# A change to a kernel

A Trainium2 kernel in raw Bass. Each change is traced through the code before it is run; then its result is given, and at the end why.

## The inputs

From the reference program:

~~~python
D_MODEL = 2048
BATCH = 1
SEQ = 512
DEPTH = 1
PLE_DIM = 256
MLA_HEADS = 8
QK_NOPE = 128
QK_ROPE = 64
V_HEAD = 128
Q_LORA = 512
KV_LORA = 256
ROPE_THETA = 10000.0
Q_BLOCK = 128
SGU_GROUPS = 8
SGU_GROUP_DIM = 128
CHUNK = 128
MLA_WIDTH = MLA_HEADS * V_HEAD
SGU_WIDTH = SGU_GROUPS * SGU_GROUP_DIM
MIX_WIDTH = MLA_WIDTH + SGU_WIDTH
OFF_CKV = Q_LORA
OFF_KR = Q_LORA + KV_LORA
OFF_U = OFF_KR + QK_ROPE
OFF_V = OFF_U + SGU_WIDTH
IN_COLS = OFF_V + SGU_WIDTH
PEER_HEADS = 8
PEER_KEYS = 128
PEER_QDIM = 256
PEER_TOPK = 16
N_EXPERTS = PEER_KEYS * PEER_KEYS
EPS = 1e-6
kernel_name = "hymba_mla_sgu_peer_ple_block"
_drawn_inputs = setup_inputs
def setup_inputs(seed: int = 0) -> dict:
    key = jax.random.key(seed)
    ks = iter(jax.random.split(key, 40))
    def nrm(shape, scale):
        return jax.random.normal(next(ks), shape, dtype=jnp.float32) * scale
    def gain(shape):
        return 1.0 + nrm(shape, 0.02)
    L = DEPTH
    x = nrm((BATCH, SEQ, D_MODEL), 1.0)
    p = nrm((DEPTH, BATCH, SEQ, PLE_DIM), 1.0)
    positions = (jax.random.randint(next(ks), (BATCH, 1), 0, 4096, dtype=jnp.int32)
                 + jnp.arange(SEQ, dtype=jnp.int32)[None, :])
    return {
        "x": x,
        "p": p,
        "positions": positions,
        "g_mix": gain((L, D_MODEL)),
        "w_in": nrm((L, D_MODEL, IN_COLS), D_MODEL ** -0.5),
        "g_cq": gain((L, Q_LORA)),
        "w_uq": nrm((L, Q_LORA, MLA_HEADS * (QK_NOPE + QK_ROPE)), Q_LORA ** -0.5),
        "g_ckv": gain((L, KV_LORA)),
        "w_ukv": nrm((L, KV_LORA, MLA_HEADS * (QK_NOPE + V_HEAD)), KV_LORA ** -0.5),
        "g_ln_sgu": gain((L, SGU_GROUPS, SGU_GROUP_DIM)),
        "b_ln_sgu": nrm((L, SGU_GROUPS, SGU_GROUP_DIM), 0.02),
        "w_sgu": nrm((L, SGU_GROUPS, CHUNK, CHUNK), CHUNK ** -0.5),
        "b_sgu": gain((L, SGU_GROUPS, CHUNK)),
        "g_out_attn": gain((L, MLA_WIDTH)),
        "g_out_sgu": gain((L, SGU_WIDTH)),
        "w_out": nrm((L, MIX_WIDTH, D_MODEL), MIX_WIDTH ** -0.5),
        "g_ffn": gain((L, D_MODEL)),
        "w_peer_q": nrm((L, D_MODEL, PEER_HEADS * PEER_QDIM), D_MODEL ** -0.5),
        "peer_k1": nrm((L, PEER_HEADS, PEER_KEYS, PEER_QDIM // 2), (PEER_QDIM // 2) ** -0.5),
        "peer_k2": nrm((L, PEER_HEADS, PEER_KEYS, PEER_QDIM // 2), (PEER_QDIM // 2) ** -0.5),
        "peer_u": nrm((L, N_EXPERTS, D_MODEL), D_MODEL ** -0.5),
        "peer_v": nrm((L, N_EXPERTS, D_MODEL), PEER_HEADS ** -0.5),
        "g_ple": gain((L, D_MODEL)),
        "w_ple_gate": nrm((L, D_MODEL, D_MODEL), D_MODEL ** -0.5),
        "w_ple_proj": nrm((L, PLE_DIM, D_MODEL), PLE_DIM ** -0.5),
        "g_final": gain((D_MODEL,)),
    }
def setup_inputs(seed=0):
    import zlib
    import numpy as np
    out = dict(_drawn_inputs(seed))
    spreads = {}
    factors = {'g_cq': 3.633,
     'g_ckv': 2.765,
     'g_ln_sgu': 23.554,
     'b_ln_sgu': 25.01,
     'b_sgu': 16.718,
     'g_out_attn': 10.805,
     'g_out_sgu': 11.006,
     'g_ffn': 10.756,
     'g_ple': 64.0,
     'g_final': 7.494}
    for name, (base, spread) in spreads.items():
        noise = np.random.default_rng([zlib.crc32(name.encode()), seed]).standard_normal(out[name].shape)
        drawn = base * np.exp(spread * noise) if base else spread * noise
        out[name] = __import__('jax').numpy.asarray(drawn.astype(out[name].dtype))
    for name, factor in factors.items():
        out[name] = (out[name] * factor).astype(out[name].dtype)
    return out
~~~

## The kernel

This version passes the check below. Parts that the changes do not touch are left out, as marked.

~~~python
import math
import concourse.bass as bass
from concourse import mybir
from contextlib import ExitStack, contextmanager
P = 128
T = 512
NT = T // P
D = 2048
KD = D // P
HEADS = 8
ROPE_D = 64
QL, KVL = 512, 256
KQ, KKV = QL // P, KVL // P
# ... lines 14 to 16 left out
EPS = 1e-6
GROUP = 4
# ... lines 19 to 30 left out
def two_pi_parts():
    parts, left = [], 2 * PI
    for _ in range(3):
        scale = 2.0 ** (8 - math.frexp(left)[1])
        parts.append(math.floor(left * scale) / scale)
        left -= parts[-1]
    return parts + [left]
# ... lines 38 to 44 stand in the diff
for _name, _marks in STREAM:
    S0[_name] = _n
    for _m in _marks:
        CUM[_n] = CUM[_n - 1] + _m
        _n += 1
NSLOTS = _n
GAINS = {}
_c = 0
for _name, _k in (("mix", KD), ("ffn", KD), ("ple", KD), ("final", KD), ("attn", 8), ("sgu", 8), ("cq", KQ), ("ckv", KKV)):
# ... lines 54 to 56 left out
class Steps:
    def __init__(self, eng, sem):
        self.eng, self.sem, self.base, self.k = eng, sem, 0, 0
    def did(self, ins):
        ins.then_inc(self.sem, 1)
        self.k += 1
    def settle(self):
        self.eng.wait_ge(self.sem, self.base + self.k)
# ... lines 65 to 72 left out
def trunk_layer(nc, a, stream, out, gates_dram, pre_dram):
    F, R, U32, I32 = mybir.dt.float32, mybir.dt.float32r, mybir.dt.uint32, mybir.dt.int32
# ... lines 75 to 79 left out
    def at(name, shape, dt, offset):
        return nc.alloc_sbuf_tensor_at(name, [P] + shape, dt, offset=base + offset)
    H0, A0, RING0, W0, M0, C0 = 0, 32 * KB, 96 * KB, 144 * KB, 176 * KB, 192 * KB
    hT = at("hT", [KD, T], F, H0)
# ... lines 84 to 90 left out
    aH = at("aH", [KD, T], R, A0)
    aL = at("aL", [KD, T], R, A0 + 32 * KB)
# ... lines 93 to 98 left out
    wH = [at(f"wH{i}", [2048], R, RING0 + (16 + 8 * i) * KB) for i in range(2)]
    wL = [at(f"wL{i}", [2048], R, RING0 + (32 + 8 * i) * KB) for i in range(2)]
    mixT = at("mixT", [KD, T], F, W0)
# ... lines 102 to 105 left out
    keys = at("keys", [HEADS, 2, KEYS], F, W0 + 8 * KB)
    gstage = [at(f"gstage{i}", [KEYS, TB], F, W0 + 16 * KB * i) for i in range(2)]
    actH = [at(f"actH{i}", [GROUP, T], R, W0 + 16 * KB * i) for i in range(2)]
    actL = [at(f"actL{i}", [GROUP, T], R, W0 + 16 * KB * i + 8 * KB) for i in range(2)]
    projT = at("projT", [KD, T], F, W0)
    sgu_rows = at("sgu_rows", [3, 8, P], F, M0)
    wsT = at("wsT", [8, P], F, M0 + 12 * KB)
    cosT = at("cosT", [T], F, M0 + 4 * KB)
# ... lines 114 to 119 stand in the diff
    match = at("match", [NT, TOPK, TOPK], F, M0)
    cand = at("cand", [NT, 256], F, M0 + 4 * KB)
    cand_rest = at("cand_rest", [NT, 256], F, M0 + 8 * KB)
    top = at("top", [2, NT, TOPK], F, M0 + 12 * KB)
    top_at = at("top_at", [2, NT, TOPK], U32, M0 + 12 * KB + 512)
    top_atf = at("top_atf", [2, NT, TOPK], F, M0 + 13 * KB)
    best = at("best", [NT, TOPK], F, M0 + 13 * KB + 512)
    best_at = at("best_at", [NT, TOPK], U32, M0 + 13 * KB + 768)
    best_k = at("best_k", [2, NT, TOPK], U32, M0 + 14 * KB)
    best_kf = at("best_kf", [2, NT, TOPK], F, M0 + 14 * KB + 512)
    gate_e = at("gate_e", [NT, TOPK], F, M0 + 15 * KB)
# ... lines 131 to 139 left out
    tmp = [at(f"tmp{i}", [T], F, C0 + 2 * KB * i) for i in range(2)]
    sq = [at(f"sq{i}", [T], F, C0 + (4 + 2 * i) * KB) for i in range(2)]
    route = at("route", [3, NT, P], F, C0)
    ssum = at("ssum", [T], F, C0 + 8 * KB)
    ut = [at(f"ut{i}", [T], F, C0 + (6 + 2 * i) * KB) for i in range(2)]
    rstd = at("rstd", [T], F, C0 + 10 * KB)
    ident = at("ident", [P], F, C0 + 12 * KB)
# ... lines 147 to 149 left out
    ones = at("ones", [P], F, C0 + 14 * KB)
# ... lines 151 to 156 left out
    rtok = at("rtok", [NT], F, C0 + 14 * KB + 1408)
    ctx = ExitStack()
    with ctx:
        ps = ctx.enter_context(nc.psum_tensor("ps", [P, 8, 512], F))
        def sem(name):
            return ctx.enter_context(nc.semaphore(name))
# ... lines 163 to 166 left out
        hi_ready, lo_ready, tile_done = sem("hi_ready"), sem("lo_ready"), sem("tile_done")
# ... lines 168 to 170 left out
        sq_ready, sq_added, sum_done, mean_ready, root_ready, rstd_ready = (
            sem("sq_ready"), sem("sq_added"), sem("sum_done"), sem("mean_ready"), sem("root_ready"), sem("rstd_ready"))
# ... lines 173 to 188 left out
        g_scaled = sem("g_scaled")
        keys_loaded = sem("keys_loaded")
        pq_copied, ps_done, tops_done, gate_sub, gate_exp, routed = (
            sem("pq_copied"), sem("ps_done"), sem("tops_done"), sem("gate_sub"), sem("gate_exp"), sem("routed"))
        hkT_done, hk_ready = sem("hkT_done"), sem("hk_ready")
        onehot_ready, gquad_done, gquad_copied = sem("onehot_ready"), sem("gquad_done"), sem("gquad_copied")
        gates_stored = [sem(f"gates_stored{i}") for i in range(2)]
        gates_loaded = [sem(f"gates_loaded{i}") for i in range(2)]
        gelu_done, act_gated, act_whi, act_wlo, h_acc = (
# ... lines 198 to 203 stand in the diff
            return {"cq": rstdL, "ckv": rstdL, "sgu": rstdB}.get(name, rstd)
        def gain(name, k):
            return gains[:, GAINS[name] + k:GAINS[name] + k + 1]
        N_SQ = {}
        _at = 0
# ... lines 209 to 215 stand in the diff
            N_SC[name] = _at
            _at += k
        @block.sync
        def _(sp):
            def load(n, src, parity):
                sp.wait_ge(lo_ready, n - 1)
                sp.dma_start(raw[parity][:, :], src).then_inc(raw_loaded[parity], 16)
            sp.dma_start(gains[:, :], a["gains"]).then_inc(gains_loaded, 16)
            sp.dma_start(raw[0][:, :], stream["v"][0, :, :]).then_inc(raw_loaded[0], 16)
            for i in range(8):
                sp.dma_start(hT[:, 2 * i:2 * i + 2, :], a["x"][:, 2 * i:2 * i + 2, :]).then_inc(x_loaded[i], 16)
                if i == 1:
                    sp.dma_start(raw[1][:, :], stream["v"][1, :, :]).then_inc(raw_loaded[1], 16)
# ... lines 229 to 235 left out
            def store_chunk(c, b):
                sp.wait_ge(gelu_done, c + 1)
                sp.dma_start(pre_dram[c, :, :], ut[b][:, :]).then_inc(pre_stored[b], 16)
# ... lines 239 to 250 left out
            def store_gates(t, b):
                sp.wait_ge(gquad_copied, 8 * t + 8)
                sp.dma_start(gates_dram[t, :, :, :], gstage[b][:, :, :]).then_inc(gates_stored[b], 16)
# ... lines 254 to 256 left out
            def load_chunk(c, b):
                if isinstance(c, int) and c < GROUP:
                    sp.wait_ge(pre_stored[b], (c - b) * 8 + 16)
                if not (isinstance(c, int) and c < 2):
                    sp.wait_ge(act_wlo, c - 1)
                sp.dma_start(tmp[b][:, :], pre_dram[c, :, :]).then_inc(pre_loaded[b], 16)
# ... lines 263 to 274 left out
            for c in range(GATES_AT + 1 + BEATS, NPRE + 2):
# ... lines 276 to 280 left out
                if c == GATES_AT + 2 + BEATS:
                    for b in range(2):
                        sp.wait_ge(gates_stored[b], 16 * (NTB // 2))
# ... lines 284 to 290 left out
            def load_prepared(g, b, first=False, last=False):
                for j in range(GROUP):
# ... lines 293 to 295 left out
                    if j == 0 and not first:
                        sp.wait_ge(act_gated, GROUP * (g - 1))
                        load_gates(g, b)
                    load_chunk(GROUP * g + j, j % 2)
            for b in range(2):
                sp.wait_ge(pre_stored[b], 16 * (NPRE // 2))
# ... lines 302 to 308 left out
            def load_group(g, b):
                for j in range(GROUP):
                    n = s0 + 8 * (g - PRE_GROUPS) + 2 * j
                    load(n, stream["pu"][GROUP * g + j, :, :], 0)
                    if j == 0:
                        sp.wait_ge(act_gated, GROUP * (g - 1))
                        load_gates(g, b)
                    load(n + 1, stream["pv"][GROUP * (g - 1) + j, :, :], 1)
            with sp.Fori(0, (NGROUPS - PRE_GROUPS) // 2) as i:
                for b in range(2):
                    load_group(2 * i + PRE_GROUPS + b, b)
            sp.wait_ge(act_gated, GROUP * (NGROUPS - 1))
            sp.dma_start(pRaw[:, :, :], a["p"]).then_inc(p_loaded, 16)
            for j in range(GROUP):
                load(S0["proj"] - GROUP + j, stream["pv"][GROUP * (NGROUPS - 1) + j, :, :], j % 2)
            for j in range(2):
                load(S0["proj"] + j, stream["proj"][j, :, :], j)
# ... lines 326 to 334 stand in the diff
            for dst, src in ((ident[:, :], a["consts"][:, 0:128]), (iota[:, :], a["consts"][:, 128:256])):
                pool.dma_start(dst, src).then_inc(consts_loaded, 16)
            pool.dma_start(wsT[:, :, :], a["ws"]).then_inc(rows_loaded, 16)
            pool.dma_start(sgu_rows[:, :, :, :].rearrange("p a b c -> p (a b c)"),
                           a["rows"].partition_broadcast(P)).then_inc(rows_loaded, 16)
            nc.gpsimd.memset(ones[:, :], 1.0).then_inc(consts_ready, 1)
            nc.gpsimd.memset(rstd[:, 0:P], 0.0).then_inc(pool_step, 1)
            pool.wait_ge(pool_step, 1)
            nc.gpsimd.affine_select(out=rstd[:, 0:P], in_=rstd[:, 0:P], compare_op=ALU.is_ge, fill=-1e30,
# ... lines 344 to 347 left out
            pool.wait_ge(act_lo, KD)
            pool.wait_ge(sq_ready, KD)
# ... lines 350 to 355 left out
            pool.wait_ge(act_lo, N_SC["sgu"])
            for i in range(4):
                pool.dma_start(hT[:, 4 * i:4 * i + 4, :], a["x"][:, 4 * i:4 * i + 4, :]).then_inc(x_again, 16)
            pool.wait_ge(act_lo, N_SC["ffn"])
            pool.dma_start(keys[:, :, :, :], a["keys"]).then_inc(keys_loaded, 16)
        @block.scalar
        def _(act):
            A = nc.scalar.activation
            def hi(n, parity, used):
                act.wait_ge(raw_loaded[parity], (n - parity) * 8 + 16)
                if not (isinstance(used, int) and used <= 0):
                    act.wait_ge(tile_done, used)
                A(wH[parity][:, :], raw[parity][:, :], ACT.Copy).then_inc(hi_ready, 1)
            def square(name, k, src):
                n = N_SQ[name] + k
                if not (isinstance(n, int) and n < 2):
                    act.wait_ge(sq_added, n - 1)
                A(sq[k0(k) % 2][:, :], src, ACT.Square).then_inc(sq_ready, 1)
            def root(name):
# ... lines 375 to 380 stand in the diff
                    A(dst[:, k, :], tmp[j % 2][:, :], ACT.Copy).then_inc(act_hi, 1)
            def gain_hi(name, k):
                A(aH[:, k, :], hT[:, k, :], ACT.Copy, scale=gain(name, k)).then_inc(act_hi, 1)
            def k0(k):
                return k if isinstance(k, int) else 0
            act.wait_ge(gains_loaded, 16)
            hi(0, 0, 0)
            for k in range(KD):
                if k % 2 == 0:
                    act.wait_ge(x_loaded[k // 2], 16)
                gain_hi("mix", k)
# ... lines 392 to 394 left out
                if k == 5:
# ... lines 396 to 398 left out
                    A(causalR[:, :], rstd[:, 0:P], ACT.Copy).then_inc(consts_ready, 1)
            hi(2, 0, CUM[0])
            root("mix")
            for cb in range(2):
# ... lines 403 to 406 left out
                for tt in range(NT):
                    act.wait_ge(tile_done, 7 * cb + 4 + tt)
                    A(vtok[:, tt, cb * 512:cb * 512 + 512], ps[:, tt, :], ACT.Gelu_apprx_tanh,
                      scale=rtok[:, tt:tt + 1]).then_inc(v_gelu, 1)
            for j in range(7):
                n = S0["c"] + j
                hi(n + 1, (n + 1) % 2, CUM[n - 1])
                if j % 2 == 0:
                    act.wait_ge(ln_var, j // 2 + 1)
                    A(ln_rstd[:, :], ln_rstd[:, :], ACT.Sqrt).then_inc(ln_std, 1)
# ... lines 417 to 419 left out
            for m in range(8):
# ... lines 421 to 430 left out
                if m == 5:
                    act.wait_ge(angle_ready, 1)
                    A(cosT[:, :], cosT[:, :], ACT.Sin).then_inc(trig_ready, 1)
# ... lines 434 to 442 left out
                A(u, u, ACT.Gelu_apprx_tanh).then_inc(u_gelu, 1)
            for s in range(3):
                n = S0["uq"] + s
                hi(n + 1, (n + 1) % 2, CUM[n - 1])
                if s == 0:
                    for k in range(KKV):
                        A(ckvH[:, k, :], cT[:, KQ + k, :], ACT.Copy).then_inc(act_hi, 1)
                for m in range(4):
# ... lines 451 to 454 left out
                    act.wait_ge(tile_done, CUM[n - 1] + m + 1)
                    A(qT[:, t, :], ps[:, 4 + t % 4, :], ACT.Copy).then_inc(uq_copied, 1)
            for s in range(2):
                n = S0["ukv"] + s
                hi(n + 1, (n + 1) % 2, CUM[n - 1])
                for m in range(8):
                    act.wait_ge(tile_done, CUM[n - 1] + m + 1)
                    dst = kT[:, m, :] if s == 0 else vA[:, m % 4, 512 * (m // 4):512 * (m // 4) + 512]
                    A(dst, ps[:, 4 + m % 4, :], ACT.Copy).then_inc(kv_copied, 1)
# ... lines 464 to 466 left out
            for n in range(ITEMS + 3):
# ... lines 468 to 477 left out
                if 0 <= m < ITEMS:
# ... lines 479 to 482 left out
                    A(probT[m % 2][:, 0:w], ps[:, 3 + m % 2, 0:w], ACT.Copy).then_inc(pt_copied, 1)
                if n >= 5 and (n - 5) % NT == 3:
                    h = (n - 5) // NT
                    act.wait_ge(o_copied, h + 1)
                    square("attn", h, mixT[:, h, :])
            for h in range((ITEMS + 2 - 5 - 3) // NT + 1, HEADS - 1):
                act.wait_ge(o_copied, h + 1)
                square("attn", h, mixT[:, h, :])
            act.wait_ge(pv_done, ITEMS)
            act.wait_ge(sgu_scaled, 8)
            for g in range(SGU_TILES):
                A(aH[:, 8 + g, :], mixT[:, 8 + g, :], ACT.Copy).then_inc(act_hi, 1)
# ... lines 495 to 502 stand in the diff
                act.wait_ge(sq_added, N_SQ["ffn"] - 1 + 2 * i + j)
                A(sq[j][:, :], hT[:, 2 * i + j, :], ACT.Square).then_inc(sq_ready, 1)
            mixed_square(0, 0)
            hi(S0["out"] + 2, 0, CUM[S0["out"]])
            mixed_square(0, 1)
            with act.Fori(1, 7) as i:
                for j in range(2):
                    hi(S0["out"] + 2 * i + j + 1, (j + 1) % 2, CUM[S0["out"] + j - 1] + 2 * i)
                    mixed_square(i, j)
            hi(S0["out"] + 15, 1, CUM[S0["out"] + 13])
# ... lines 513 to 519 left out
            def gelu(uc, b):
                act.wait_ge(chunk_scaled, uc + 1)
                A(ut[b][:, :], ut[b][:, :], ACT.Gelu_apprx_tanh).then_inc(gelu_done, 1)
            def head(h, b, i, m, lead=lambda: None, exps=lambda: None):
# ... lines 524 to 526 left out
                for s in range(2):
                    act.wait_ge(tile_done, CUM[m + s] + 8 * i)
                    A(pqT[b][:, s, :], ps[:, s, :], ACT.Copy).then_inc(pq_copied, 1)
# ... lines 530 to 535 left out
            def gate_exps(h):
                act.wait_ge(gate_sub, h + 1)
                for t in range(NT):
                    ins = A(gate_e[:, t, :], gate_e[:, t, :], ACT.Exp, scale=rtok[:, t:t + 1])
                ins.then_inc(gate_exp, 1)
# ... lines 541 to 545 left out
                    head(h, 1 - b, i, S0["pq"] + 4 + 4 * b, lead=lambda: gelu(2 * h - 1, 1), exps=lambda: gate_exps(h - 1))
            head(7, 1, 3, S0["pq"] + 4, lead=lambda: gelu(13, 1), exps=lambda: gate_exps(6))
# ... lines 548 to 576 left out
            def weight_hi(uc, j, b, src):
                act.wait_ge(act_gated, uc + 1)
                A(actH[b][:, j, :], src[:, :], ACT.Copy).then_inc(act_whi, 1)
# ... lines 580 to 605 left out
            last = S0["proj"] - GROUP
            for j in range(GROUP):
                hi(last + j + 1, (j + 1) % 2, CUM[last + j - 1])
                if j == 0:
                    act.wait_ge(p_loaded, 16)
                    A(pH[:, :, :], pRaw[:, :, :], ACT.Copy).then_inc(p_hi, 1)
                for m in range(4):
                    act.wait_ge(h_acc, 16 * (NGROUPS - 1) + 4 * j + m + 1)
                    square("ple", 4 * j + m, hT[:, 4 * j + m, :])
                    gain_hi("ple", 4 * j + m)
            for s in range(2):
                n = S0["proj"] + s
                if s == 1:
                    root("ple")
                hi(n + 1, (n + 1) % 2, CUM[n - 1])
# ... lines 621 to 629 stand in the diff
                act.wait_ge(sq_added, N_SQ["final"] - 1 + 2 * i + j)
                A(sq[j][:, :], hT[:, 2 * i + j, :], ACT.Square).then_inc(sq_ready, 1)
            for j in range(2):
                gate_tile(0, j)
# ... lines 634 to 642 stand in the diff
            st = Steps(dve, dve_step)
            def hold():
                V.tensor_copy(held[:, :], ones[:, 0:1])
            def lo(n, parity):
                dve.wait_ge(hi_ready, n + 1)
                V.tensor_tensor(wL[parity][:, :], raw[parity][:, :], wH[parity][:, :].bitcast(F), ALU.subtract).then_inc(lo_ready, 1)
            def add_square(name, k, first=False, par=None):
                n = N_SQ[name] + k
                dve.wait_ge(sq_ready, n + 1)
                s = sq[k % 2 if par is None else par]
                if first:
                    if not (isinstance(n, int) and n == 0):
                        dve.wait_ge(sum_done, NORMS[name])
                    V.tensor_copy(ssum[:, :], s[:, :]).then_inc(sq_added, 1)
                else:
                    dve.wait_ge(sq_added, n)
                    V.tensor_tensor(ssum[:, :], ssum[:, :], s[:, :], ALU.add).then_inc(sq_added, 1)
            def mean_of(name, width, bank):
# ... lines 661 to 670 stand in the diff
                dve.wait_ge(rstd_ready, NORMS[name] + 1)
            def scale_split(name, tiles, hi_dst, lo_dst):
                def low(j):
                    dve.wait_ge(act_hi, N_SC[name] + j + 1)
                    k = tiles[j][0]
                    V.tensor_tensor(lo_dst[:, k, :], tmp[j % 2][:, :], hi_dst[:, k, :].bitcast(F), ALU.subtract).then_inc(act_lo, 1)
                for j, (k, src, g, r) in enumerate(tiles):
                    if j >= 2:
                        dve.wait_ge(act_lo, N_SC[name] + j - 1)
                    V.scalar_tensor_tensor(tmp[j % 2][:, :], src, g, r[:, :], ALU.mult, ALU.mult).then_inc(act_scaled, 1)
                    if j >= 1:
                        low(j - 1)
                low(len(tiles) - 1)
            def gain_lo(name, k):
                dve.wait_ge(act_hi, N_SC[name] + k + 1)
                V.scalar_tensor_tensor(aL[:, k, :], hT[:, k, :], gain(name, k), aH[:, k, :].bitcast(F),
                                       ALU.mult, ALU.subtract).then_inc(act_lo, 1)
            def token_rms(n, bank):
                dve.wait_ge(tok_done, n)
                V.tensor_copy(rtok[:, :], ps[:, bank, 0:NT]).then_inc(tok_ready, 1)
# ... lines 691 to 704 left out
            def layer_norm(t):
# ... lines 706 to 712 left out
                V.tensor_scalar_add(ln_rstd[:, :], ln_mv[:, :, 1], EPS).then_inc(ln_var, 1)
# ... lines 714 to 723 left out
                V.tensor_tensor(v, v, sgu_rows[:, 2, :, :].rearrange("p a b -> p (a b)"), ALU.add).then_inc(v_ready, 1)
# ... lines 725 to 781 left out
            for s in range(3):
# ... lines 783 to 789 left out
                for g in range(4 * s, 4 * s + 4):
# ... lines 791 to 801 left out
                    V.tensor_tensor(mixT[:, 8 + g, :], mixT[:, 8 + g, :], tmp[g % 2][:, :], ALU.mult).then_inc(sgu_ready, 1)
# ... lines 803 to 805 left out
            def rope(j, src, dst):
# ... lines 807 to 810 left out
                V.tensor_tensor(dst, tmp[0][:, :], tmp[1][:, :], ALU.add).then_inc(rope_ready, 1)
# ... lines 812 to 820 left out
            for g in range(SGU_TILES):
                V.scalar_tensor_tensor(mixT[:, 8 + g, :], mixT[:, 8 + g, :], gain("sgu", g), rstdB[:, :],
                                       ALU.mult, ALU.mult).then_inc(sgu_scaled, 1)
            lo(S0["out"], 0)
            ITEMS = HEADS * NT
            for n in range(ITEMS + 1):
                if n == 8:
                    lo(S0["out"] + 1, 1)
                if n < ITEMS:
# ... lines 830 to 833 left out
                    V.tensor_scalar(nbias[:, n:n + 1], smax[:, n:n + 1], -SCALE, None, ALU.mult).then_inc(nbias_ready, 1)
                if n >= 1:
# ... lines 836 to 838 left out
                    st.did(V.reciprocal(rinv[:, m:m + 1], rsum[:, m:m + 1]))
                    st.settle()
                    V.tensor_scalar(prob[m % 2][:, 0:w], prob[m % 2][:, 0:w], rinv[:, m:m + 1], None, ALU.mult).then_inc(p_ready, 1)
                if n >= NT + 4 and n % NT == 0 or n == ITEMS:
                    for h in ([n // NT - 2] if n < ITEMS else [HEADS - 2, HEADS - 1]):
                        dve.wait_ge(pv_done, NT * (h + 1))
                        V.tensor_copy(mixT[:, h, :], ps[:, 5 + h % 2, :]).then_inc(o_copied, 1)
                        if h >= 1:
                            add_square("attn", h - 1, first=h == 1)
            def sgu_lo(g):
                dve.wait_ge(act_hi, N_SC["sgu"] + g + 1)
# ... lines 850 to 863 stand in the diff
                    lo(S0["out"] + 2 * i + j + 1, (j + 1) % 2)
                dve.wait_ge(tile_done, CUM[S0["out"] + j] + 2 * i)
                V.tensor_tensor(hT[:, 2 * i + j, :], hT[:, 2 * i + j, :], ps[:, j, :], ALU.add).then_inc(h_mixed, 1)
            residual(0, 0, split=False)
            add_square("ffn", 0, first=True)
            residual(0, 1)
            add_square("ffn", 1)
            with dve.Fori(1, 7) as i:
                for j in range(2):
                    residual(i, j)
                    add_square("ffn", 2 * i + j, par=j)
# ... lines 875 to 1010 left out
            def one_hots(t, qs):
                for q in qs:
# ... lines 1013 to 1018 left out
                    for k in range(4):
                        ins = V.tensor_scalar(oh2[:, b, k, :], iota[:, :], hk[:, 2, bass.ds(4 * u + k, 1)],
# ... lines 1021 to 1040 left out
            def accumulate(q, tiles, done):
                for m in range(4):
# ... lines 1043 to 1046 left out
                    V.tensor_tensor(h, h, ps[:, 2 + m, :], ALU.add).then_inc(h_acc, 1)
# ... lines 1048 to 1088 left out
            last = S0["proj"] - GROUP
            for j in range(GROUP):
                lo(last + j + 1, (j + 1) % 2)
                if j == 0:
                    dve.wait_ge(p_hi, 1)
                    V.tensor_tensor(pL[:, :, :], pRaw[:, :, :], pH[:, :, :].bitcast(F), ALU.subtract).then_inc(p_lo, 1)
                accumulate(j, CUM[last + j - 1], 16 * (NGROUPS - 1))
                for m in range(4):
                    add_square("ple", 4 * j + m, first=j + m == 0)
                    gain_lo("ple", 4 * j + m)
            lo(S0["proj"] + 1, 1)
# ... lines 1100 to 1108 stand in the diff
                    dve.wait_ge(h_gated, m - 1)
                V.tensor_tensor(tmp[j][:, :], ps[:, j, :], rstd[:, :], ALU.mult).then_inc(g_scaled, 1)
                dve.wait_ge(sig_done, m + 1)
                st.did(V.tensor_tensor(tmp[j][:, :], tmp[j][:, :], projT[:, m, :], ALU.mult))
                st.settle()
                V.tensor_tensor(hT[:, m, :], hT[:, m, :], tmp[j][:, :], ALU.add).then_inc(h_gated, 1)
                add_square("final", m, first=first, par=j)
            for j in range(2):
                gated(0, j, first=j == 0)
# ... lines 1118 to 1128 stand in the diff
            def three(out, wh, wl, xh, xl, start, stop):
                mm(out, wh, xh, start=start, stop=False)
                mm(out, wh, xl, start=False, stop=False)
                return mm(out, wl, xh, start=False, stop=stop)
# ... lines 1133 to 1138 stand in the diff
                    ins = mm(ps[:, bank, t:t + 1], rstd[:, t * P:(t + 1) * P], ident[:, 0:1], start=True, stop=True)
                ins.then_inc(tok_done, 1)
            def tile(n, parity, bank, order=range(KD), waits=None, after=None, every=1):
                pe.wait_ge(lo_ready, n + 1)
                for j, k in enumerate(order):
                    if waits is not None:
                        pe.wait_ge(act_lo, waits + j + 1)
                    w = slice(k * P, (k + 1) * P)
                    ins = three(ps[:, bank, :], wH[parity][:, w], wL[parity][:, w], aH[:, k, :], aL[:, k, :],
                                j == 0, j == KD - 1)
                    if after is not None and j % every == every - 1 and j < KD - 1:
                        after(ins, j // every)
                ins.then_inc(tile_done, 1)
                if after is not None and every > 1:
                    after(ins, KD // every - 1)
            def v_block(cb, waits=None):
                for s in range(4):
                    pe.wait_ge(lo_ready, S0["v"] + 4 * cb + s + 1)
                    for tt in range(NT):
                        if s == 0 and waits is None:
                            pe.wait_ge(v_gelu, tt + 1)
                        for k4 in range(4):
# ... lines 1161 to 1165 left out
                            ins = three(ps[:, tt, :], aH[:, k, t], aL[:, k, t], wH[s % 2][:, w], wL[s % 2][:, w], k == 0, k == KD - 1)
                        if s == 3 or tt == NT - 1:
                            ins.then_inc(tile_done, 1)
# ... lines 1169 to 1191 left out
            def spatial(g):
                if g >= 4:
                    pe.wait_ge(sgu_ready, g - 3)
                for c in range(NT):
                    t = slice(c * P, (c + 1) * P)
                    ins = mm(ps[:, g % 4, t], vtok[:, c, g * P:(g + 1) * P], wsT[:, g, :], start=True, stop=True)
# ... lines 1198 to 1206 left out
            for s in range(3):
                n = S0["uq"] + s
                pe.wait_ge(lo_ready, n + 1)
                for m in range(4):
# ... lines 1211 to 1215 left out
                    for k in range(KQ):
                        w = slice(k * 512 + m * P, k * 512 + (m + 1) * P)
                        ins = three(ps[:, 4 + t % 4, :], wH[n % 2][:, w], wL[n % 2][:, w], cqH[:, k, :], cqL[:, k, :], k == 0, k == KQ - 1)
# ... lines 1219 to 1224 left out
            for s in range(2):
# ... lines 1226 to 1229 left out
                for m in range(8):
# ... lines 1231 to 1234 left out
                    for k in range(KKV):
                        if s == 0:
                            w = slice(k * 1024 + m * P, k * 1024 + (m + 1) * P)
                            ins = three(ps[:, 4 + m % 4, :], wH[n % 2][:, w], wL[n % 2][:, w], ckvH[:, k, :], ckvL[:, k, :], k == 0, k == 1)
                        else:
                            w = slice(k * 1024 + (m // 4) * 512, k * 1024 + (m // 4) * 512 + 512)
                            t = slice((m % 4) * P, (m % 4 + 1) * P)
                            ins = three(ps[:, 4 + m % 4, :], ckvH[:, k, t], ckvL[:, k, t], wH[n % 2][:, w], wL[n % 2][:, w], k == 0, k == 1)
                    ins.then_inc(tile_done, 1)
# ... lines 1244 to 1253 left out
            pe.wait_ge(mean_ready, NORMS["sgu"] + 1)
            ITEMS = HEADS * NT
            for n in range(ITEMS + 3):
                if n < ITEMS:
# ... lines 1258 to 1266 left out
                    mm(ps[:, n % 3, t], identR[:, :], causalR[:, :], start=False, stop=True).then_inc(score_done, 1)
                m = n - 2
                if 0 <= m < ITEMS:
# ... lines 1270 to 1274 left out
                    for j in range(m % NT + 1):
                        s = slice(j * P, (j + 1) * P)
                        ins = nc.tensor.transpose(ps[:, 3 + m % 2, s], prob[m % 2][:, s], ident[:, :])
                    ins.then_inc(pt_done, 1)
                m = n - 3
                if 0 <= m < ITEMS:
# ... lines 1281 to 1284 left out
                    for j in range(qt + 1):
                        s = slice(j * P, (j + 1) * P)
                        ins = mm(ps[:, 5 + h % 2, qt * P:(qt + 1) * P], vA[:, j, h * P:(h + 1) * P], probT[m % 2][:, s],
                                 start=j == 0, stop=j == qt)
                    ins.then_inc(pv_done, 1)
            pe.wait_ge(lo_ready, S0["out"] + 2)
            for i in range(KD):
                k = OUT_ORDER[i]
                pe.wait_ge(act_lo, N_SC["sgu"] + i + 1)
                w = slice(k * P, (k + 1) * P)
                for j in range(2):
                    ins = three(ps[:, j, :], wH[j][:, w], wL[j][:, w], aH[:, k, :], aL[:, k, :], i == 0, i == KD - 1)
# ... lines 1297 to 1303 stand in the diff
                    tile(S0["out"] + 2 * i + j, j, j)
            pe.wait_ge(h_mixed, 13)
            tile(S0["out"] + 14, 0, 0)
            pe.wait_ge(h_mixed, 14)
            tile(S0["out"] + 15, 1, 1, after=lambda ins, j: ins.then_inc(a_read, 1))
            def scores(h, b):
                for s in range(2):
                    pe.wait_ge(pq_copied, 2 * h + s + 1)
                    for t in range(NT):
                        ts = slice(t * P, (t + 1) * P)
                        ins = mm(ps[:, 2 + 2 * b + s, ts], pqT[b][:, s, ts], keys[:, h, s, :], start=True, stop=True)
                    ins.then_inc(ps_done, 1)
# ... lines 1316 to 1339 left out
            head_slots(0, 0, waits=N_SC["ffn"])
# ... lines 1341 to 1348 left out
            pe.wait_ge(routed, HEADS)
            for r in range(3):
                for t in range(NT):
                    ins = nc.tensor.transpose(ps[:, r, t * P:(t + 1) * P], route[:, r, t, :], ident[:, :])
                ins.then_inc(hkT_done, 1)
            c = GATES_AT - 1
            u_slot(n0 + c, c % 2, c, c)
            def gate_beat(t, b, first=False):
                def quad(_, q):
# ... lines 1358 to 1361 left out
                    for k in range(4):
                        ins = mm(ps[:, 2 + q, k * P:(k + 1) * P], oh1[:, q % 2, k, :], oh2[:, q % 2, k, :], start=True, stop=True)
                    ins.then_inc(gquad_done, 1)
# ... lines 1365 to 1373 left out
            def v_slot(n, parity, g, q, b, first=False):
                pe.wait_ge(lo_ready, n + 1)
                if q == 0:
                    pe.wait_ge(act_wlo, GROUP * (g + 1))
                for m in range(4):
                    if not (first and q == 0):
                        pe.wait_ge(h_acc, 16 * g + 4 * q + m - 3)
                    for c in range(GROUP):
                        w = slice(c * 512 + m * P, c * 512 + (m + 1) * P)
                        ins = three(ps[:, 2 + m, :], wH[parity][:, w], wL[parity][:, w], actH[b][:, c, :], actL[b][:, c, :], c == 0, c == GROUP - 1)
                    ins.then_inc(tile_done, 1)
# ... lines 1385 to 1403 left out
            for s in range(2):
                n = S0["proj"] + s
                pe.wait_ge(lo_ready, n + 1)
                for m in range(8):
# ... lines 1408 to 1411 left out
                    for k in range(2):
                        w = slice(k * 1024 + m * P, k * 1024 + (m + 1) * P)
                        ins = three(ps[:, 2 + m % 4, :], wH[s][:, w], wL[s][:, w], pH[:, k, :], pL[:, k, :], k == 0, k == 1)
                    ins.then_inc(tile_done, 1)
                if s == 0:
                    norm_sum("ple", 7)
# ... lines 1418 to 1428 stand in the diff
    import concourse.bacc as bacc
    from concourse.bass_utils import run_bass_kernel_spmd
    v = {k: np.asarray(x) for k, x in inputs.items()}
    w_in = v["w_in"][0]
    off_kr, off_u, off_v = QL + KVL, QL + KVL + ROPE_D, QL + KVL + ROPE_D + 1024
    def tiles(w):
# ... lines 1435 to 1463 left out
    half = ROPE_D // 2
# ... lines 1465 to 1485 left out
~~~

## The check

Each version is built for the chip and then run in the instruction-level simulator with its race detector on. The run must end, and the outputs must be finite and agree with the reference within bounds. A version can fail by a data race, a semaphore race, a deadlock, NaN or inf, wrong values, a read of memory that it has not written, or a refusal by the build. The simulator fills memory that was never written with NaN and refuses most reads of bytes that still belong to an earlier tile.

## Change 1, to the kernel above

~~~diff
--- before.py
+++ after.py
@@ -38,7 +38,7 @@
 ROUND = 12582912.0
 PEER_SLOTS = [1] * (NPRE - Q_CHUNKS) + [4] * (NPRE - GROUP) + [1, 4] * (KEYS - NPRE) + [4] * GROUP
 STREAM = [("v", [1, 1, 1, 4] * 2), ("c", [1] * 7), ("u", [1] * 8), ("uq", [4] * 3), ("ukv", [8] * 2),
-          ("out", [1] * 16), ("pq", [1] * 4 * HEADS), ("peer", PEER_SLOTS), ("proj", [8] * 2), ("gate", [1] * 16)]
+          ("out", [1] * 16), ("pq", [1] * 4 * HEADS), ("peer", PEER_SLOTS), ("proj", [8] * 2), ("gate", [1] * 14 + [2] * 2)]
 S0 = {}
 CUM = {-2: 0, -1: 0}
 _n = 0
@@ -114,6 +114,7 @@
     sinT = at("sinT", [T], F, M0 + 6 * KB)
     krT = at("krT", [T], F, M0 + 8 * KB)
     rstdB = at("rstdB", [T], F, M0 + 10 * KB)
+    diag = at("diag", [NT, P], F, M0)
     prob = [at(f"prob{i}", [T], F, M0 + 2 * i * KB) for i in range(2)]
     probT = [at(f"probT{i}", [T], F, M0 + (12 + 2 * i) * KB) for i in range(2)]
     rest = at("rest", [8, KEYS], F, M0)
@@ -198,6 +199,8 @@
             sem("gelu_done"), sem("act_gated"), sem("act_whi"), sem("act_wlo"), sem("h_acc"))
         p_loaded, p_hi, p_lo, proj_copied = sem("p_loaded"), sem("p_hi"), sem("p_lo"), sem("proj_copied")
         sig_done, h_gated = sem("sig_done"), sem("h_gated")
+        row_summed, row_mean, row_root, row_diag, row_spread = (
+            sem("row_summed"), sem("row_mean"), sem("row_root"), sem("row_diag"), sem("row_spread"))
         out_ready, out_stored = sem("out_ready"), sem("out_stored")
         block = ctx.enter_context(nc.Block())
         def rstd_of(name):
@@ -209,7 +212,7 @@
         for name, k in (("mix", 16), ("cq", 4), ("ckv", 2), ("sgu", 8), ("attn", 8), ("ffn", 16), ("ple", 16), ("final", 16)):
             N_SQ[name] = _at
             _at += k
-        NORMS = {n: i for i, n in enumerate(N_SQ)}
+        NORMS = {"mix": 0, "cq": 1, "ckv": 2, "sgu": 3, "attn": 4, "ffn": 4, "ple": 5, "final": 6}
         N_SC = {}
         _at = 0
         for name, k in (("mix", 16), ("cq", 4), ("ckv", 2), ("sgu", 8), ("attn", 8), ("ffn", 16), ("ple", 16)):
@@ -326,9 +329,11 @@
             with sp.Fori(0, 8) as i:
                 for j in range(2):
                     load(S0["gate"] + 2 * i + j, stream["gate"][2 * i + j, :, :], j)
-            for i in range(8):
-                sp.wait_ge(out_ready, 2 * i + 2)
-                sp.dma_start(out[:, 2 * i:2 * i + 2, :], hT[:, 2 * i:2 * i + 2, :]).then_inc(out_stored, 16)
+            for half in range(2):
+                t = slice(256 * half, 256 * half + 256)
+                for i in range(4):
+                    sp.wait_ge(out_ready, 16 * half + 4 * i + 4)
+                    sp.dma_start(out[:, 4 * i:4 * i + 4, t], hT[:, 4 * i:4 * i + 4, t]).then_inc(out_stored, 16)
             sp.wait_ge(out_stored, 16 * 8)
         @block.gpsimd
         def _(pool):
@@ -375,6 +380,9 @@
                 act.wait_ge(mean_ready, NORMS[name] + 1)
                 dst = rstd_of(name)
                 A(dst[:, :], dst[:, :], ACT.Sqrt).then_inc(root_ready, 1)
+            def row_root_of(n, t):
+                act.wait_ge(row_mean, n)
+                A(rtok[:, t], rtok[:, t], ACT.Sqrt).then_inc(row_root, 1)
             def split_hi(name, order, dst):
                 for j, k in enumerate(order):
                     act.wait_ge(act_scaled, j + 1)
@@ -495,8 +503,8 @@
                 if g == 0:
                     act.wait_ge(o_copied, HEADS)
                     square("attn", HEADS - 1, mixT[:, HEADS - 1, :])
-                if g == 6:
-                    root("attn")
+                if g == 4:
+                    row_root_of(1, slice(0, NT))
             split_hi("attn", range(8), aH)
             def mixed_square(i, j):
                 act.wait_ge(h_mixed, 2 * i + j + 1)
@@ -621,9 +629,8 @@
                 for m in range(8):
                     act.wait_ge(tile_done, CUM[n - 1] + m + 1)
                     A(projT[:, 8 * s + m, :], ps[:, 2 + m % 4, :], ACT.Copy).then_inc(proj_copied, 1)
-            def gate_tile(i, j, last=False):
-                if not last:
-                    hi(S0["gate"] + 2 * i + j + 1, (j + 1) % 2, CUM[S0["gate"] + j - 1] + 2 * i)
+            def gate_tile(i, j):
+                hi(S0["gate"] + 2 * i + j + 1, (j + 1) % 2, CUM[S0["gate"] + j - 1] + 2 * i)
                 act.wait_ge(g_scaled, 2 * i + j + 1)
                 A(tmp[j][:, :], tmp[j][:, :], ACT.Sigmoid).then_inc(sig_done, 1)
                 act.wait_ge(h_gated, 2 * i + j + 1)
@@ -634,9 +641,17 @@
             with act.Fori(1, 7) as i:
                 for j in range(2):
                     gate_tile(i, j)
-            for j in range(2):
-                gate_tile(7, j, last=j == 1)
-            root("final")
+            hi(S0["gate"] + 15, 1, CUM[S0["gate"] + 13])
+            for half in range(2):
+                t = slice(256 * half, 256 * half + 256)
+                for j in range(2):
+                    n = 14 + 2 * half + j
+                    act.wait_ge(g_scaled, n + 1)
+                    A(tmp[j][:, t], tmp[j][:, t], ACT.Sigmoid).then_inc(sig_done, 1)
+                    act.wait_ge(h_gated, n + 1)
+                    act.wait_ge(sq_added, N_SQ["final"] - 1 + n)
+                    A(sq[j][:, t], hT[:, 14 + j, t], ACT.Square).then_inc(sq_ready, 1)
+                row_root_of(2 + half, slice(2 * half, 2 * half + 2))
         @block.vector
         def _(dve):
             V = nc.vector
@@ -661,10 +676,18 @@
                 dst = rstd_of(name)
                 dve.wait_ge(sum_done, NORMS[name] + 1)
                 V.tensor_scalar(dst[:, :], ps[:, bank, :], 1.0 / width, EPS, ALU.mult, ALU.add).then_inc(mean_ready, 1)
+            def row_mean_of(n, width, bank, t):
+                dve.wait_ge(row_summed, n)
+                V.tensor_scalar(rtok[:, t], ps[:, bank, t], 1.0 / width, EPS, ALU.mult, ALU.add).then_inc(row_mean, 1)
+            def row_inverse(n, t):
+                dve.wait_ge(row_root, n)
+                st.did(V.reciprocal(rtok[:, t], rtok[:, t]))
+                st.settle()
+                count = t.stop - t.start
+                V.tensor_tensor(diag[:, t, :], ident[:, :].unsqueeze(1).to_broadcast([P, count, P]),
+                                rtok[:, t].unsqueeze(2).to_broadcast([P, count, P]), ALU.mult).then_inc(row_diag, 1)
             def inverse_root(name, width, bank):
                 mean_of(name, width, bank)
-                invert(name)
-            def invert(name):
                 dst = rstd_of(name)
                 dve.wait_ge(root_ready, NORMS[name] + 1)
                 V.reciprocal(dst[:, :], dst[:, :]).then_inc(rstd_ready, 1)
@@ -850,14 +873,16 @@
                 V.tensor_tensor(aL[:, 8 + g, :], mixT[:, 8 + g, :], aH[:, 8 + g, :].bitcast(F), ALU.subtract).then_inc(act_lo, 1)
             sgu_lo(0)
             add_square("attn", HEADS - 1)
-            for g in range(1, 5):
+            for g in range(1, 3):
                 sgu_lo(g)
-            mean_of("attn", 1024, 7)
-            for g in range(5, 7):
+            row_mean_of(1, 1024, 7, slice(0, NT))
+            for g in range(3, 5):
                 sgu_lo(g)
-            invert("attn")
-            sgu_lo(7)
-            scale_split("attn", [(k, mixT[:, k, :], gain("attn", k), rstd) for k in range(8)], aH, aL)
+            row_inverse(1, slice(0, NT))
+            for g in range(5, 8):
+                sgu_lo(g)
+            dve.wait_ge(row_spread, 1)
+            scale_split("attn", [(k, mixT[:, k, :], gain("attn", k), ps[:, 7, :]) for k in range(8)], aH, aL)
             dve.wait_ge(x_again, 64)
             def residual(i, j, split=True):
                 if split:
@@ -1100,9 +1125,8 @@
             inverse_root("ple", D, 7)
             lo(S0["gate"], 0)
             dve.wait_ge(proj_copied, 16)
-            def gated(i, j, last=False, first=False):
-                if not last:
-                    lo(S0["gate"] + 2 * i + j + 1, (j + 1) % 2)
+            def gated(i, j, first=False):
+                lo(S0["gate"] + 2 * i + j + 1, (j + 1) % 2)
                 m = 2 * i + j
                 dve.wait_ge(tile_done, CUM[S0["gate"] + j] + 2 * i)
                 if not first and not (isinstance(i, int) and i == 0):
@@ -1118,11 +1142,52 @@
             with st.loop(6, 2) as i:
                 for j in range(2):
                     gated(i + 1, j)
+            lo(S0["gate"] + 15, 1)
+            def half_scaled(half, j):
+                t = slice(256 * half, 256 * half + 256)
+                dve.wait_ge(tile_done, CUM[S0["gate"] + 13] + 2 * half + j + 1)
+                dve.wait_ge(h_gated, 12 + 2 * half + j + 1)
+                V.tensor_tensor(tmp[j][:, t], ps[:, 2 * half + j, t], rstd[:, t], ALU.mult).then_inc(g_scaled, 1)
+            def half_gated(half, j):
+                t = slice(256 * half, 256 * half + 256)
+                n = 14 + 2 * half + j
+                dve.wait_ge(sig_done, n + 1)
+                st.did(V.tensor_tensor(tmp[j][:, t], tmp[j][:, t], projT[:, 14 + j, t], ALU.mult))
+                st.settle()
+                V.tensor_tensor(hT[:, 14 + j, t], hT[:, 14 + j, t], tmp[j][:, t], ALU.add).then_inc(h_gated, 1)
+            def half_square(half, j):
+                t = slice(256 * half, 256 * half + 256)
+                n = N_SQ["final"] + 14 + 2 * half + j
+                dve.wait_ge(sq_ready, n + 1)
+                dve.wait_ge(sq_added, n)
+                V.tensor_tensor(ssum[:, t], ssum[:, t], sq[j][:, t], ALU.add).then_inc(sq_added, 1)
+            def final(half, tiles):
+                t = slice(256 * half, 256 * half + 256)
+                dve.wait_ge(row_spread, 2 + half)
+                dve.wait_ge(h_gated, 16 + 2 * half)
+                for k in tiles:
+                    V.scalar_tensor_tensor(hT[:, k, t], hT[:, k, t], gain("final", k), ps[:, 7 - half, t],
+                                           ALU.mult, ALU.mult).then_inc(out_ready, 1)
             for j in range(2):
-                gated(7, j, last=j == 1)
-            inverse_root("final", D, 7)
-            for k in range(KD):
-                V.scalar_tensor_tensor(hT[:, k, :], hT[:, k, :], gain("final", k), rstd[:, :], ALU.mult, ALU.mult).then_inc(out_ready, 1)
+                half_scaled(0, j)
+                half_gated(0, j)
+                half_square(0, j)
+            row_mean_of(2, D, 7, slice(0, 2))
+            row_inverse(2, slice(0, 2))
+            half_scaled(1, 0)
+            half_gated(1, 0)
+            half_square(1, 0)
+            final(0, range(10))
+            half_scaled(1, 1)
+            final(0, range(10, 12))
+            half_gated(1, 1)
+            final(0, range(12, 14))
+            half_square(1, 1)
+            final(0, range(14, 15))
+            row_mean_of(3, D, 6, slice(2, 4))
+            row_inverse(3, slice(2, 4))
+            final(0, range(15, 16))
+            final(1, range(16))
         @block.tensor
         def _(pe):
             mm = nc.tensor.matmul
@@ -1133,6 +1198,15 @@
             def norm_sum(name, bank):
                 pe.wait_ge(sq_added, N_SQ[name] + {"cq": 4, "ckv": 2, "sgu": 8, "attn": 8}.get(name, 16))
                 mm(ps[:, bank, :], ones[:, :], ssum[:, :], start=True, stop=True).then_inc(sum_done, 1)
+            def row_sums(name, count, bank, t):
+                pe.wait_ge(sq_added, N_SQ[name] + count)
+                for i in range(t.start, t.stop):
+                    ins = mm(ps[:, bank, i:i + 1], ssum[:, i * P:(i + 1) * P], ones[:, 0:1], start=True, stop=True)
+                ins.then_inc(row_summed, 1)
+            def row_spread_out(n, bank, t):
+                pe.wait_ge(row_diag, n)
+                mm(ps[:, bank, t.start * P:t.stop * P], ones[:, :], diag[:, t, :].rearrange("p t k -> p (t k)"),
+                   start=True, stop=True).then_inc(row_spread, 1)
             def token_rms(n, bank):
                 pe.wait_ge(rstd_ready, n)
                 for t in range(NT):
@@ -1297,7 +1371,9 @@
                     if i == KD - 1:
                         ins.then_inc(tile_done, 1)
                 if i == 0:
-                    norm_sum("attn", 7)
+                    row_sums("attn", 8, 7, slice(0, NT))
+                if i == 5:
+                    row_spread_out(1, 7, slice(0, NT))
             with pe.Fori(1, 7) as i:
                 for j in range(2):
                     pe.wait_ge(h_mixed, 2 * i + j - 1)
@@ -1418,11 +1494,26 @@
             pe.wait_ge(act_lo, N_SC["ple"] + KD)
             tile(S0["gate"], 0, 0)
             tile(S0["gate"] + 1, 1, 1)
-            with pe.Fori(1, 8) as i:
+            with pe.Fori(1, 7) as i:
                 for j in range(2):
                     pe.wait_ge(g_scaled, 2 * i + j - 1)
                     tile(S0["gate"] + 2 * i + j, j, j)
-            norm_sum("final", 7)
+            for half in range(2):
+                t = slice(256 * half, 256 * half + 256)
+                for j in range(2):
+                    pe.wait_ge(lo_ready, S0["gate"] + 15 + j)
+                    if half == 0:
+                        pe.wait_ge(g_scaled, 13 + j)
+                    for k in range(KD):
+                        w = slice(k * P, (k + 1) * P)
+                        ins = three(ps[:, 2 * half + j, t], wH[j][:, w], wL[j][:, w], aH[:, k, t], aL[:, k, t], k == 0, k == KD - 1)
+                        if (half, j, k) == (1, 0, 10):
+                            row_sums("final", 16, 7, slice(0, 2))
+                        if (half, j, k) == (1, 1, 4):
+                            row_spread_out(2, 7, slice(0, 2))
+                    ins.then_inc(tile_done, 1)
+            row_sums("final", 18, 6, slice(2, 4))
+            row_spread_out(3, 6, slice(2, 4))
 OUT_ORDER = list(range(8, 16)) + list(range(8))
 def kernel(**inputs):
     import numpy as np
~~~

### Trace

1. Hunks in diff order.
- STREAM: "gate" marks become `[1] * 14 + [2] * 2`, so the tile_done total grows by 2.
- `diag` [4,128] F at M0, 2 KB, over prob[0] and match.
- Five row_* semaphores.
- NORMS renumbered: ffn 4, ple 5, final 6.
- SP stores become eight half-column DMAs.
- ACT: `row_root_of`; root("attn") replaced at g==4; gate tiles 14 and 15 split into token halves.
- DVE: row_mean_of and row_inverse; `invert` folded away; attn scaling reads ps bank 7; tail rewritten.
- PE: row_sums and row_spread_out; tail uses banks 0–3, 6 and 7.

2. Do the NORMS counts still agree? sum_done is incremented by norm_sum only: mix 1, cq 2, ckv 3, sgu 4, ffn 5, ple 6. `dve.wait_ge(sum_done, NORMS[name] + 1)` gives ffn 5, ple 6. mean_ready, root_ready and rstd_ready each lose attn too. The first ffn add waits sum_done >= 4, which sgu already met, so it no longer protects ssum from the attn sum. The guard is now row_mean_of(1), `dve.wait_ge(row_summed, 1)`, earlier on the DVE. The first final add waits sum_done >= 6, which is ple's sum. The PE call of `token_rms(n, bank)` for ffn is left out; its n must now be 5 against rstd_ready. Its argument is not printed, nor is any other call of `invert`.

3. Attn order, possible cycle? ACT does g=0, square 7, g=1..4, then waits row_mean 1. DVE does sgu_lo(0), add_square 7, sgu_lo(1), sgu_lo(2) (act_hi for g=2 is issued before ACT's stop), then waits row_summed 1. PE at i=0 needs sgu_lo(0), then sq_added attn+8, both already made. DVE proceeds: row_mean, sgu_lo(3), sgu_lo(4) (g=4 is copied before the root), then row_inverse waits row_root 1. ACT is free, so g=5..7 follow. PE at i=5 needs sgu_lo(5), issued after row_inverse without a PE wait, then row_diag 1. DVE waits row_spread 1 after sgu_lo(7). No cycle.

4. Arithmetic. row_sums: lhsT `ssum[:, i*P:(i+1)*P]` is [128,128] and rhs `ones[:, 0:1]` is [128,1], so column i holds each token's sum, token on partition. After 1/width, EPS, Sqrt and reciprocal, `diag[p,t,k] = ident[p,k] * rtok[p,t]`. ones.T @ diag yields rtok[k,t] at column t*128+k on every partition: the old rstd layout. The outputs have 1, 512 or 256 fp32 columns inside one bank, SBUF operands and PSUM output: legal.

5. Does bank 7's reuse clobber? row_sums writes columns 0:4, each matmul a complete start and stop group. The Trainium skill's PSUM page says a first_mm matmul clears written bits across the bank but not data, so the earlier columns keep their values. The spread overwrites columns 0:4 only after row_diag, which follows the DVE read. Banks 0 and 1 hold the open out groups, and bank 7 is a different region. Bank 7's earlier user was ordered by `pe.wait_ge(mean_ready, NORMS["sgu"] + 1)` or older.

6. diag over prob[0]: are transposes still reading? DVE writes diag after row_root, hence after row_summed, on a PE matmul issued after all transposes. The TensorE page states that matmuls complete in program order. DVE also waited pv_done 32. Later DVE tenants of M0 come after row_spread 1, so PE's read is finished. In the tail, diag[:,0:2] and [:,2:4] are disjoint.

7. New DVE reader of ident: who orders the load? PE multiplied by ident in token_rms, and DVE waited on tok_done for it, far earlier. rtok's old readers are the V gelus, consumed by DVE before these writes, and the gate exps, consumed by DVE before the tail's writes. In row_inverse, `st.settle()` separates the reciprocal from the multiply that reads it.

8. scale_split now takes `ps[:, 7, :]` as its second tensor. The first is mixT in SBUF and the gain is a pointer scalar: one PSUM tensor input, allowed. PE meanwhile writes banks 0 and 1, so no collision.

9. Gate loops. ACT gate_tile runs i=0..6; at i=6, j=1 it makes hi(14, parity 0) after tile 12, and then `hi(S0["gate"] + 15, 1, CUM[S0["gate"] + 13])` waits tile 13, the last reader of wH[1]. DVE makes lo(15) after that hi. PE Fori(1,7) makes tiles 2..13. Half 0 waits lo_ready for slot 14+j and g_scaled 13+j, meaning tile 12 or 13 has been read out of bank j. Slots 14 and 15 stay loaded through both halves, as no later hi exists.

10. Tail counts, with h_gated, g_scaled and sig_done at 14 each. half_scaled(0,0): tile_done C+1, h_gated 13; g_scaled becomes 15; ACT n=14 waits 15, sig_done 15; half_gated waits 15, h_gated 15; the square waits sq_added N+13 (sq[0]'s tile 12 added), sq_ready N+15; half_square waits N+15 and sq_added N+14. j=1 repeats to 16. Second half: n=16 and 17, tile_done C+3 and C+4, counts 17 and 18. `12 + 2*half + j + 1` is 15 then 16, both earlier DVE adds. All agree.

11. Tail deadlock? DVE waits row_summed 2 after 16 squares. PE reaches half 1, j=0, k=10 without any g_scaled wait, since banks 2 and 3 are used; their proj contents were copied under proj_copied 16 before the first g_scaled. It then waits sq_added N+16, present. ACT waits row_mean 2 after its second square. row_diag 2 follows; PE ends j=0, giving C+3, and at j=1, k=4 waits row_diag 2, giving row_spread 2. final(0) runs after that. half_square(1,1) gives N+18, PE's last row_sums gives row_summed 3, and ACT root 3, DVE diag and row_spread 3 follow. It ends.

12. Overlaps in the tail? row_sums on columns 0:256 of ssum and half_square(1, ·) on 256:512: disjoint. final(0) overwrites hT[:,k,0:256] after row_spread 2, which depends on all squares of that half. ACT's later reads are hT[:,14+j,256:512]: disjoint. PE writes banks 2, 3 and 6 while DVE reads 7; at half_scaled(1,0) DVE reads 2 while PE writes 3. Bank 6 is fresh to this phase and has no live reader in printed code. final(1) reads `ps[:, 6, 256:512]`, what row_spread_out(3, 6, 2:4) writes.

13. Stores: out_ready comes tiles 0..15 of half 0 in order, then half 1; waits 4,8,12,16 and 20,..,32 match. Column halves are disjoint from later DVE writes. Eight DMAs make 128, equal to `16 * 8`.

14. Weighing. No printed line fails. The riskiest new access is diag over prob[0], closed by `dve.wait_ge(row_root, n)` resting on row_summed. What remains is the unprinted token_rms argument and other unseen NORMS or `invert` users. The forecast is a pass.

Verdict before the run: it passes the check (chance of passing: 87 in 100).

### Result

The version passed the check.

## Why change 1 passed

A near version deadlocked:

~~~text
DeadlockException: Deadlock detected!
simulate(): machine quiescent with 7 timeline(s) still parked — deadlock:
  The program has branches, so an instruction said to be still to come may never run.
  Core 0: DVE is stuck at I-6355 (TensorTensor, kernel.py:663): hi_ready (Sem114) is 333 and must be >= 334. Everything found on this core that adds to it has run; ACT I-2553 (Activation, kernel.py:373) is the last in program order.
  Core 0: PE is stuck at I-13000 (EventSemaphore, just before kernel.py:1195): lo_ready (Sem115) is 333 and must be >= 334. DVE I-6355 (TensorTensor, kernel.py:663) would add 1, but DVE is stuck at it.
[cut]
~~~

From that version to this one:

~~~diff
--- before.py
+++ after.py
@@ -630,7 +630,6 @@
                     act.wait_ge(tile_done, CUM[n - 1] + m + 1)
                     A(projT[:, 8 * s + m, :], ps[:, 2 + m % 4, :], ACT.Copy).then_inc(proj_copied, 1)
-            def gate_tile(i, j, last=False):
-                if not last:
-                    hi(S0["gate"] + 2 * i + j + 1, (j + 1) % 2, CUM[S0["gate"] + j - 1] + 2 * i)
+            def gate_tile(i, j):
+                hi(S0["gate"] + 2 * i + j + 1, (j + 1) % 2, CUM[S0["gate"] + j - 1] + 2 * i)
                 act.wait_ge(g_scaled, 2 * i + j + 1)
                 A(tmp[j][:, :], tmp[j][:, :], ACT.Sigmoid).then_inc(sig_done, 1)
@@ -643,4 +642,5 @@
                 for j in range(2):
                     gate_tile(i, j)
+            hi(S0["gate"] + 15, 1, CUM[S0["gate"] + 13])
             for half in range(2):
                 t = slice(256 * half, 256 * half + 256)
~~~

Where it could most easily have broken is the last weight slot. Before the change `gate_tile(7, 0)` converted slot `S0["gate"] + 15`. The change removes the `gate_tile(7, j)` calls that followed `act.Fori(1, 7)`; that loop is unchanged, and its last trip, i=6, j=1, converts slot 2·6+1+1 = 14. Slot 15 then has only `hi(S0["gate"] + 15, 1, CUM[S0["gate"] + 13])`, which waits for tile 13, the last reader of `wH[1]` before the overwrite.

The near version differs in effect only by lacking that line; dropping `last` is inert, since neither printed call there passes it. DVE still runs `lo(S0["gate"] + 15, 1)`, whose `dve.wait_ge(hi_ready, n + 1)` needs 334 and finds 333, with every ACT increment run. PE waits for the matching `lo_ready` 334, from `S0["gate"] + 15 + j` at j=1, so `S0["gate"]` is 318. The code decides: each slot needs one `hi` before its `lo`, and one `lo` before its matmuls. The message names the stuck waits.

The rest holds: squares, row sums, root, diagonal and spread form an acyclic chain. The simulator pass settles nothing about the chip.

The trace in hindsight. The forecast was right. Step 9 decided it: it recounted `hi(14, parity 0)` at i=6, j=1 and found slot 15 made by the added `hi`, with DVE's `lo(15)` after it. Steps 10 and 11 closed the tail's counts and order. Steps 2, 5 and 12 rested in part on left-out lines: the argument of the ffn `token_rms`, any other `invert` call, bank 7's earlier user and "Bank 6 is fresh". The pass settles those for this simulator run only.

To carry over. When the tail of a software-pipelined loop is rewritten, list each slot and find its one conversion on every engine in the chain, above all the last slot, which the removed tail calls used to convert and the loop does not reach.
